# A change to a kernel

A Trainium2 kernel in raw Bass. Each change is traced through the code before it is run; then its result is given, and at the end why.

## The inputs

From the reference program:

~~~python
D_MODEL = 1024
BATCH = 1
SEQ = 256
DEPTH = 2
CHUNK = 64
N_A_LAYERS = DEPTH // 2
N_B_LAYERS = DEPTH - N_A_LAYERS
N_DENSE_LAYERS = (DEPTH + 1) // 2
N_MOE_LAYERS = DEPTH // 2
A_QK_DIM = 64
A_V_DIM = 2 * A_QK_DIM
A_HEADS = D_MODEL // (2 * A_QK_DIM)
A_QK_WIDTH = A_HEADS * 2 * A_QK_DIM
A_V_WIDTH = A_HEADS * A_V_DIM
B_HEAD_DIM = 64
B_Q_HEADS = D_MODEL // B_HEAD_DIM
B_KV_HEADS = 4
B_GROUP = B_Q_HEADS // B_KV_HEADS
WINDOW = 128
WINDOW_CHUNKS = WINDOW // CHUNK
BAND = WINDOW_CHUNKS * CHUNK
N_BUCKETS = 32
MAX_DISTANCE = 128
N_BIAS_HEADS = B_Q_HEADS
D_FF = 2816
N_EXPERTS = 8
TOP_K = 2
D_EXPERT = 3584
Q_BLOCK = 128
MOE_BLOCK = 256
ADA_SCALE = 0.5
EPS = 1e-6
NEG_INF = -1e30
kernel_name = "yoco_diffattn_swa_sink_moe_encoder"
_drawn_inputs = setup_inputs
def setup_inputs(seed: int = 0) -> dict:
    key = jax.random.key(seed)
    ks = iter(jax.random.split(key, 40))
    D = D_MODEL
    def w(shape, fan_in, scale=1.0):
        return jax.random.normal(next(ks), shape, jnp.float32) * (scale * fan_in ** -0.5)
    def gain(shape):
        return 1.0 + 0.05 * jax.random.normal(next(ks), shape, jnp.float32)
    def small(shape, s):
        return s * jax.random.normal(next(ks), shape, jnp.float32)
    return {
        "x": jax.random.normal(next(ks), (BATCH, SEQ, D), jnp.float32),
        "c": jax.random.normal(next(ks), (BATCH, D), jnp.float32),
        "ada_w": w((DEPTH, D, 6 * D), D, ADA_SCALE),
        "ada_b": small((DEPTH, 6 * D), 0.02),
        "norm_attn": gain((DEPTH, D)),
        "norm_ffn": gain((DEPTH, D)),
        "rel_bias": small((N_BUCKETS, N_BIAS_HEADS), 0.5),
        "a_w_qkv": w((N_A_LAYERS, D, 2 * A_QK_WIDTH + A_V_WIDTH), D),
        "a_q_norm": gain((N_A_LAYERS, A_QK_DIM)),
        "a_k_norm": gain((N_A_LAYERS, A_QK_DIM)),
        "a_lambda": small((N_A_LAYERS, 4, A_QK_DIM), 0.1),
        "a_subln": gain((N_A_LAYERS, A_V_DIM)),
        "a_w_o": w((N_A_LAYERS, A_V_WIDTH, D), A_V_WIDTH),
        "kv_ada_w": w((D, 2 * D), D, ADA_SCALE),
        "kv_ada_b": small((2 * D,), 0.02),
        "kv_norm": gain((D,)),
        "kv_w": w((D, 2 * B_KV_HEADS * B_HEAD_DIM), D),
        "kv_k_norm": gain((B_HEAD_DIM,)),
        "b_w_q": w((N_B_LAYERS, D, B_Q_HEADS * B_HEAD_DIM), D),
        "b_q_norm": gain((N_B_LAYERS, B_HEAD_DIM)),
        "b_sinks": small((N_B_LAYERS, B_Q_HEADS), 0.5),
        "b_w_o": w((N_B_LAYERS, B_Q_HEADS * B_HEAD_DIM, D), B_Q_HEADS * B_HEAD_DIM),
        "ffn_w_in": w((N_DENSE_LAYERS, D, 2 * D_FF), D),
        "ffn_w_out": w((N_DENSE_LAYERS, D_FF, D), D_FF),
        "moe_router_w": w((N_MOE_LAYERS, D, N_EXPERTS), D),
        "moe_router_b": small((N_MOE_LAYERS, N_EXPERTS), 0.01),
        "moe_w_in": w((N_MOE_LAYERS, N_EXPERTS, D, 2 * D_EXPERT), D),
        "moe_w_out": w((N_MOE_LAYERS, N_EXPERTS, D_EXPERT, D), D_EXPERT),
    }
def setup_inputs(seed=0):
    import zlib
    import numpy as np
    out = dict(_drawn_inputs(seed))
    spreads = {}
    factors = {'norm_attn': 3.619,
     'a_q_norm': 5.012,
     'a_k_norm': 6.124,
     'a_subln': 2.823,
     'kv_ada_b': 4.77,
     'kv_norm': 3.817,
     'kv_k_norm': 7.118,
     'b_q_norm': 8.0,
     'b_sinks': 8.0,
     'moe_router_b': 13.69}
    for name, (base, spread) in spreads.items():
        noise = np.random.default_rng([zlib.crc32(name.encode()), seed]).standard_normal(out[name].shape)
        drawn = base * np.exp(spread * noise) if base else spread * noise
        out[name] = __import__('jax').numpy.asarray(drawn.astype(out[name].dtype))
    for name, factor in factors.items():
        out[name] = (out[name] * factor).astype(out[name].dtype)
    return out
~~~

## The kernel

This version passes the check below. Parts that the changes do not touch are left out, as marked.

~~~python
import math
from contextlib import ExitStack
from itertools import islice
import concourse.bass as bass
import numpy as np
from concourse import mybir
ALU = mybir.AluOpType
ACT = mybir.ActivationFunctionType
AX = mybir.AxisListType.X
F32 = mybir.dt.float32
F32R = mybir.dt.float32r
I32 = mybir.dt.int32
P = 128
D = 1024
KT = D // P
TB = 2
# ... lines 17 to 20 left out
HEADS = 8
NBIAS = 16
D_FF = 2816
FC = 256
FF_STEPS = D_FF // FC
N_EXP = 8
D_EXP = 3584
EC = 512
E_STEPS = D_EXP // EC
# ... lines 30 to 36 left out
U_FF = U_WO + KT
FF_IN = KT // 2
FF_OUT = FC // P
U_KV = U_FF + FF_STEPS * (FF_IN + FF_OUT)
U_BQ = U_KV + KT // 2
U_BO = U_BQ + KT
U_MOE = U_BO + KT
E_IN = KT
E_OUT = EC // P
E_UNITS = E_IN + E_OUT
MOE_STEPS = N_EXP * E_STEPS
U_END = U_MOE + MOE_STEPS * E_UNITS
MOD0 = (0, 1, 2, 3, 4, 6)
MOD1 = (0, 1, 2, 3, 4, 5)
MODKV = (7, 8)
# ... lines 52 to 64 stand in the diff
SCALE_AT = (17, 19, 21, 23)
# ... lines 66 to 81 left out
DVE_EARLY = len(DVE_PIECES)
DVE_QKV = DVE_PIECES.index((3, 0))
DVE_FF = DVE_EARLY + LATE_PRODUCTS
MOD_READY_EARLY = 6
# ... lines 86 to 92 stand in the diff
    return 16 * (place // RAW_SLOTS + 1)
class Units:
    def __init__(self, first, turn=0, per_turn=0):
        assert per_turn % RAW_SLOTS == 0
        self.first, self.turn, self.per = first, turn, per_turn
    def raw(self, k):
        return ring(self.first + k) % RAW_SLOTS
    def split(self, k):
        return (self.first + k) % SPLIT_SLOTS
    def count(self, k):
        return self.turn * self.per + (self.first + k) if self.per else self.first + k
    def landed(self, k):
        n = 16 * (ring(self.first + k) // RAW_SLOTS + 1)
        return self.turn * (16 * self.per // RAW_SLOTS) + n if self.per else n
class Chain:
    def __init__(self, engine, sem):
        self.engine, self.sem, self.n, self.base = engine, sem, 0, None
# ... lines 110 to 113 left out
def trunk(nc, t):
    ctx = ExitStack()
    with ctx:
        def sb(name, shape, dtype=F32):
            return ctx.enter_context(nc.sbuf_tensor(name, shape, dtype))
        def sem(name):
            return ctx.enter_context(nc.semaphore(name))
# ... lines 121 to 123 left out
        MOD = sb("MOD", [P, 9, D])
        SHR = sb("SHR", [P, 4 * D + NBIAS])
        X = sb("X", [P, TB, D])
        H = sb("H", [P, TB, D])
        HT_HI = sb("HT_HI", [P, KT, TB * P], F32R)
        HT_LO = sb("HT_LO", [P, KT, TB * P], F32R)
# ... lines 130 to 132 left out
        W4 = sb("W4", [P, D])
        S = sb("S", [P, 2, 2, 256])
        CST = sb("CST", [P, CST_COLS])
# ... lines 136 to 144 left out
        ss = sb("ss", [P, TB, 16])
# ... lines 146 to 148 left out
        rt = sb("rt", [P, 8, TB * N_EXP])
        flag = sb("flag", [1, 1], I32)
        tokid = sb("tokid", [P, TB])
# ... lines 152 to 154 left out
        pick = sb("pick", [P, 4, TB * N_EXP])
        PS = ctx.enter_context(nc.psum_tensor("PS", [P, 8, 512], F32))
# ... lines 157 to 159 left out
        ident = CST[:, CST_IDENT:CST_IDENT + P]
        tri = CST[:, CST_TRI:CST_TRI + P]
        iota = CST[:, CST_IOTA:CST_IOTA + P]
# ... lines 163 to 197 left out
        XT_HI = HT_HI[:, 0:4, :].rearrange("p a (b s) -> p (a b) s", b=2)
        XT_LO = HT_LO[:, 0:4, :].rearrange("p a (b s) -> p (a b) s", b=2)
        def f32(ap):
            return ap.bitcast(F32)
# ... lines 202 to 205 left out
        w_used = sem("w_used")
# ... lines 207 to 210 left out
        mod_ready = sem("mod_ready")
# ... lines 212 to 217 left out
        cst_landed = sem("cst_landed")
# ... lines 219 to 247 left out
        attn = {}
# ... lines 249 to 251 left out
        x_new = sem("x_new")
# ... lines 253 to 283 left out
        sc_psum = sem("sc_psum")
# ... lines 285 to 290 stand in the diff
        e_at_psum, e_at_hi, e_at = sem("e_at_psum"), sem("e_at_hi"), sem("e_at")
        ey_ready = sem("ey_ready")
# ... lines 293 to 302 left out
        def overflow_flag(engine):
            engine.wait_ge(flag_ready, 1)
            return engine.value_load(flag[0:1, 0:1], min_val=0, max_val=1)
# ... lines 306 to 445 left out
        def _(pool):
# ... lines 447 to 506 left out
            def moe(p):
                pool.wait_ge(slots_ready, p + 1)
                gathered(XG, H_ROWS, slot_tok[:, 1:2], xg_landed)
                for e in range(N_EXP - 1):
                    if e + 2 < N_EXP:
                        pool.wait_ge(g_psum, N_EXP * p + e + 2)
                        gathered(XG, H_ROWS, slot_tok[:, e + 2:e + 3], xg_landed)
                    pool.wait_ge(ey_ready, N_EXP * p + e + 2)
                    if p and e == 0:
                        for i in range(TB):
                            pool.wait_ge(picked[i], 32)
                    pool.dma_start(Y_ROWS.ap()[e * P:(e + 1) * P, :], Y).then_inc(y_stored, 16)
                    pool.wait_ge(y_stored, 16 * ((N_EXP - 1) * p + e + 1))
                pool.wait_ge(rows_ready, p + 1)
                if p:
                    pool.wait_ge(x_picked, 2 * TB)
                for i in range(TB):
                    for k in range(2):
                        gathered(PICKED[i][k], Y_ROWS, tok_row[:, 2 * i + k:2 * i + k + 1], picked[i])
# ... lines 526 to 534 stand in the diff
        @block.scalar
        def _(act):
# ... lines 537 to 539 left out
            def hi(u, *units):
                for k in units:
                    act.wait_ge(w_landed[u.raw(k)], u.landed(k))
                    if u.first + k >= SPLIT_SLOTS:
                        act.wait_ge(w_used, u.count(k - SPLIT_SLOTS) + 1)
                    nc.scalar.activation(WHI[:, u.split(k), :], WRAW[:, u.raw(k), :], ACT.Copy
                                         ).then_inc(w_hi, 1)
# ... lines 547 to 555 left out
            def load_table(func):
                n = tables[0]
                tables[0] += 1
                nc.scalar.activation(rt[:, 7, n:n + 1], ones[:, 0:1], func)
            roots = [0]
            def root(ap):
                roots[0] += 1
                act.wait_ge(var_ready, roots[0])
                nc.scalar.activation(ap, ap, ACT.Sqrt).then_inc(root_ready, 1)
# ... lines 565 to 568 left out
            def mod_rows(slot, bank, halves_before):
                act.wait_ge(mod_sum, halves_before + 2)
                nc.scalar.activation(MOD[:, slot, :], pair(bank), ACT.Copy).then_inc(mod_ready, 2)
# ... lines 572 to 589 left out
            def attention(a, early=None, between=None):
# ... lines 591 to 613 left out
                                         scale=sm[:, n % S_BUFS, 8:9]).then_inc(sems["o_ready"], 1)
# ... lines 615 to 617 left out
                if a == "A":
                    act.wait_ge(w_used, U_WO)
                    for i in range(TB):
                        nc.scalar.activation(V[:, i, :], pair(4 + 2 * i), ACT.Copy).then_inc(v_copied, 1)
                for n in range(n_all):
# ... lines 623 to 625 left out
                    if n and a == "A":
# ... lines 627 to 640 stand in the diff
            act.dma_start(relb[:, :], t["rel_bias"]).then_inc(toep_in, 16)
            act.dma_start(onehot, t["onehot"]).then_inc(toep_in, 16)
            act.dma_start(X[:, :, :], x_v).then_inc(x_landed, 16)
            act.dma_start(CST[:, :], t["cst"]).then_inc(cst_landed, 16)
# ... lines 645 to 676 left out
            act.wait_ge(w_used, U_QKV + 2 * KT)
# ... lines 678 to 681 left out
            hi(u, 24, 25)
            transposed(4, lambda n: K[:, n // 2, (n % 2) * 512:(n % 2) * 512 + 512], 1, range(0, 4), qkt_psum)
            hi(u, 26, 27)
            load_table(ACT.Exp)
# ... lines 686 to 692 stand in the diff
            ht_his(1, scale=gcol[:, 2:3])
            hi(u, *range(28, 32))
            norm_root(0, 1)
            mod_rows(MOD0[3], 2, 4)
# ... lines 697 to 700 left out
            def f_silu(u, k):
                act.wait_ge(w_used, u.count(k) + 1)
# ... lines 703 to 723 left out
            f_silu(Units(U_FF), FF_IN - 1)
# ... lines 725 to 738 stand in the diff
            act.wait_ge(w_used, U_BQ)
            for i in range(TB):
                nc.scalar.activation(KV[:, i, :], PS[:, 4 + i, :], ACT.Copy).then_inc(kv_copied, 1)
# ... lines 742 to 755 left out
            act.wait_ge(w_used, U_BO)
# ... lines 757 to 761 left out
            nc.scalar.activation(wr_hi[:, :], wr[:, :], ACT.Copy).then_inc(wr_hi_ready, 1)
            norm_root(0, 5)
            hi(u, *range(16, 19))
# ... lines 765 to 783 stand in the diff
                    act.wait_ge(w_used, u.count(k) + 1)
                    nc.scalar.activation(ESIL, PS[:, 0, :], ACT.Silu).then_inc(e_silu, 1)
# ... lines 786 to 807 stand in the diff
                act.wait_ge(selt_psum, p + 1)
                nc.scalar.activation(SELT, PS[:, 7, 0:TB * P], ACT.Copy).then_inc(selt_ready, 1)
                with act.Fori(2, E_STEPS - 1) as j:
# ... lines 811 to 818 stand in the diff
        @block.vector
        def _(dve):
# ... lines 821 to 824 left out
            def lo(u, *units):
                for k in units:
                    dve.wait_ge(w_hi, u.count(k) + 1)
                    V_.tensor_tensor(WLO[:, u.split(k), :], WRAW[:, u.raw(k), :],
                                     f32(WHI[:, u.split(k), :]), ALU.subtract).then_inc(w_lo, 1)
# ... lines 830 to 936 left out
                                     bc(sm[:, n % S_BUFS, 8:10], 64), ALU.mult).then_inc(sems["o_ready"], 1)
# ... lines 938 to 962 left out
            V_.tensor_reduce(neglam[:, 0:2], lv[:, :, 0, :], axis=AX, op=ALU.add).then_inc(sq_read, 1)
# ... lines 964 to 966 left out
            V_.tensor_scalar(nx[:, :, 1:2], nx[:, :, 0:1], 1.0 / D, EPS, ALU.mult, ALU.add).then_inc(var_ready, 1)
# ... lines 968 to 970 left out
# ... lines 971 to 976 stand in the diff
# ... lines 977 to 980 left out
            dve.wait_ge(ada_pe, len(EARLY_PE))
# ... lines 982 to 992 left out
            def lo_and_products(k, n):
                lo(u, k)
                for piece in islice(rest, n):
                    early_product(piece)
# ... lines 997 to 1005 left out
            chain(V_.tensor_scalar(gcol[:, 2:3], gcol[:, 2:3], 1.0 - LAM_INIT, None, ALU.mult))
            def heads_of(ap, h):
                return ap.rearrange("p (h d) -> p h d", h=h)
# ... lines 1009 to 1019 stand in the diff
            dve.wait_ge(bias_landed, 16 * TOEP_HEADS)
            dve.wait_ge(bias_masked, 1)
            biased("A", 0)
# ... lines 1023 to 1063 left out
            def f_pair(it):
                u = Units(first + it * RAW_SLOTS)
                for b in range(2):
# ... lines 1067 to 1070 left out
                    lo(u, 6 * b + 4, 6 * b + 5)
                    late_products(FF_PRODUCTS[it * 2 + b] - 4)
# ... lines 1073 to 1083 stand in the diff
            residual(1, MOD0[5])
            for i in range(TB):
# ... lines 1086 to 1091 stand in the diff
                norm(i, MOD1[1], MOD[:, MOD1[0], :], 4)
            u = Units(U_BQ)
            lo(u, 0, 1)
# ... lines 1095 to 1120 left out
            V_.tensor_tensor(wr_lo[:, :], wr[:, :], f32(wr_hi[:, :]), ALU.subtract).then_inc(wr_ready, 1)
            dve.wait_ge(mod_ready, MOD_READY_EARLY + 2 * (LATE_SCALE_F + 1))
            fold(MOD1[4], MOD[:, MOD1[4], :], 5)
            dve.wait_ge(block_out, 4)
# ... lines 1125 to 1146 stand in the diff
            shape4 = [P, TB, N_EXP, N_EXP]
            above = W4[:, 0:128].rearrange("p (i e f) -> p i e f", i=TB, e=N_EXP)
            equal = W4[:, 128:256].rearrange("p (i e f) -> p i e f", i=TB, e=N_EXP)
# ... lines 1150 to 1168 left out
            V_.tensor_scalar(flag[:, :], small[0:1, 6:7], float(P), None, ALU.is_gt).then_inc(flag_ready, 1)
            def moe(p):
                steps0 = MOE_STEPS * p
                if p:
                    V_.tensor_scalar(rt[:, 5, :], rt[:, 5, :], -float(P), None, ALU.add).then_inc(pos_next, 1)
                    dve.wait_ge(pos_next, 1)
                for e in range(N_EXP):
# ... lines 1176 to 1185 stand in the diff
                    chain(V_.scalar_tensor_tensor(valid3, expert, float(N_EXP - 1), valid3, ALU.is_lt, ALU.mult))
# ... lines 1187 to 1193 stand in the diff
                        chain(V_.tensor_reduce(small[:, 8 + 2 * k:10 + 2 * k], part3, axis=AX, op=ALU.add))
# ... lines 1195 to 1200 stand in the diff
                                                  small[:, 8 + 2 * k + i:9 + 2 * k + i])
# ... lines 1202 to 1205 left out
                def selw():
                    e = N_EXP - 1
                    for i in range(TB):
                        V_.tensor_scalar(SELW[:, i, :], iota, pos[:, i, e:e + 1], wt[:, i, e:e + 1],
                                         ALU.is_equal, ALU.mult).then_inc(selw_ready, 1)
                def add_picked(n):
# ... lines 1212 to 1217 left out
                    V_.scalar_tensor_tensor(X[:, i, :], PICKED[i][k], tok_w[:, 2 * i + k:2 * i + k + 1], X[:, i, :],
                                            ALU.mult, ALU.add).then_inc(x_picked, 1)
                def slots():
                    dve.wait_ge(slots_psum, p + 1)
                    V_.tensor_copy(slot_tok[:, :], PS[:, 7, 0:N_EXP]).then_inc(slots_ready, 1)
                def y(e, last):
                    dve.wait_ge(w_used, last)
# ... lines 1225 to 1230 stand in the diff
                                     f32(XT_HI.rearrange("p k s -> p (k s)")), ALU.subtract).then_inc(xt_ready, 1)
                def act(s):
                    dve.wait_ge(e_silu, s + (steps0 + 1))
                    V_.tensor_tensor(EACT, ESIL, PS[:, 1, :], ALU.mult).then_inc(e_act, 1)
# ... lines 1235 to 1247 stand in the diff
                def steps(e, before=None):
                    turn = e * E_STEPS
                    step(Units(base, turn, E_UNITS) if not isinstance(e, int) else Units(base + turn * E_UNITS),
                         turn + 1, before)
                    with dve.Fori(1, E_STEPS - 1) as j:
                        step(Units(base, turn + j, E_UNITS), j + (turn + 1))
                def turn_over(e):
                    xt(e + 1)
                    last = e * E_STEPS + (E_STEPS - 1)
# ... lines 1257 to 1270 stand in the diff
                    turn_over(e)
                e = N_EXP - 1
                turn = e * E_STEPS
# ... lines 1274 to 1285 left out
                for half in range(2):
                    cols = slice(half * 512, half * 512 + 512)
                    V_.tensor_tensor(Y[:, cols], PS[:, 3 + half, :], MOD[:, MOD1[5], cols], ALU.mult
                                     ).then_inc((ey_half, ey_ready)[half], 1)
                for half in range(2):
                    cols = slice(half * 512, half * 512 + 512)
                    for i in range(TB):
# ... lines 1293 to 1301 stand in the diff
        @block.tensor
        def _(pe):
# ... lines 1304 to 1311 left out
            def block_products(u, k, i, bank):
                s, rows = u.split(k), slice(i * P, i * P + P)
# ... lines 1314 to 1344 left out
            def ht_transposes(src, parts):
                for i, half, ready, count in parts:
                    pe.wait_ge(ready, count)
                    for k in range(4 * half, 4 * half + 4):
                        at = (k % 2) * 256 + i * P
# ... lines 1350 to 1361 left out
            def keep_clock(bank, count):
                for _ in range(count):
                    mm(PS[:, bank, :], HT_HI[:, 0, 0:P], HT_HI[:, 0:2, :].rearrange("p k s -> p (k s)"))
# ... lines 1365 to 1385 left out
            def logits(a, *ns):
                sems = attn[a]
                for n in ns:
# ... lines 1389 to 1391 left out
                    for m in range(2):
                        rows = slice(m * 64, m * 64 + 64)
# ... lines 1394 to 1399 left out
            def attention(a, ahead):
                sems = attn[a]
                def transposes(n):
# ... lines 1403 to 1409 left out
                    for m in range(1 if a == "A" else 2):
                        for kt in range(i + 1):
                            at = m * 256 + kt * P
# ... lines 1413 to 1419 left out
                        pe.wait_ge(sems["o_ready"], n)
# ... lines 1421 to 1435 left out
                for n in range(n_all):
# ... lines 1437 to 1443 left out
                    if n:
                        products(n - 1)
                    if a == "A":
                        scale_pieces(n)
                if a == "B":
                    pe.wait_ge(sems["biased"], n_all)
                    ht_transposes(Q, [(0, half, sems["o_ready"], HEADS) for half in range(2)])
                products(n_all - 1)
# ... lines 1452 to 1456 left out
            pe.wait_ge(cst_landed, 16)
# ... lines 1458 to 1465 left out
            def early_piece(c, k):
# ... lines 1467 to 1469 left out
                for half in range(2):
                    done = mm(PS[:, 4 + half, :], condT[:, k:k + 1].broadcast_to([P, P]),
# ... lines 1472 to 1479 left out
            def mod_sums(used, slot, bank):
                pe.wait_ge(ada_used, used)
                for half in range(2):
                    mm(PS[:, bank + half, :], ones, MOD[:, slot, half * 512:half * 512 + 512]
                       ).then_inc(mod_sum, 1)
# ... lines 1485 to 1537 left out
            def f_out(u, k0, c, start, stop):
                split_ready(u, k0)
                s = u.split(k0)
                for i in range(TB):
                    rows = slice(c * 256 + i * P, c * 256 + i * P + P)
# ... lines 1543 to 1577 left out
            for i in range(TB):
                for c in range(2):
                    split_ready(u, c)
                    s, rows = u.split(c), slice(c * 256 + i * P, c * 256 + i * P + P)
# ... lines 1582 to 1585 left out
                    if i:
                        last.then_inc(w_used, 1)
                if i == 0:
# ... lines 1589 to 1598 stand in the diff
            for k in range(KT // 2):
                split_ready(u, k)
                pe.wait_ge(ht_lo, 12 + k + 1)
                s = u.split(k)
                for kt in range(2):
                    cols, kk = slice(kt * 512, kt * 512 + 512), 2 * k + kt
                    for i in range(TB):
                        rows = slice(i * P, i * P + P)
                        last = split_mm(PS[:, 4 + i, :], HT_HI[:, kk, rows], HT_LO[:, kk, rows], WHI[:, s, cols],
# ... lines 1608 to 1613 stand in the diff
                pe.wait_ge(kdup_ready, 4)
                for b in range(2):
                    for j in (2 * b, 2 * b + 1):
                        for i in range(TB):
                            at = (j % 2) * 256 + i * P
# ... lines 1619 to 1628 left out
                logits("B", 0, 1)
            project_by_block(Units(U_BQ), 4, 16,
                             {(0, 1): kbt_transposes, (1, 5): first_queries, (1, 6): first_logits})
            logits("B", 2)
            attention("B", 3)
            ht_transposes(Q, [(1, half, attn["B"]["o_ready"], HEADS + 4 * half + 4) for half in range(2)])
            project_by_block(Units(U_BO), 4, 20, {})
            ht_transposes(H, h_parts(5, BLOCKS[:2]))
            pe.wait_ge(x_new, 6)
            mod_sums(DVE_FF + KT, LATE_SLOTS[LATE_GATE_F], 6)
# ... lines 1639 to 1641 left out
            for k in range(KT):
                pe.wait_ge(ht_lo, 24 + k // 2 + 1)
                e = slice(k * N_EXP, (k + 1) * N_EXP)
                last = split_mm(PS[0:N_EXP, 4, 0:TB * P], wr_hi[:, e], wr_lo[:, e], HT_HI[:, k, :], HT_LO[:, k, :],
                                k == 0, k == KT - 1)
            last.then_inc(r_by_expert, 1)
            pe.wait_ge(r_sbuf, 1)
            for i in range(TB):
                last = nc.tensor.transpose(PS[:, 5, i * N_EXP:(i + 1) * N_EXP], by_expert[:, i * P:(i + 1) * P],
                                           ident[0:N_EXP, 0:N_EXP])
            last.then_inc(r_logits, 1)
            pe.wait_ge(mask_ready, 1)
            m0, m1 = rt[:, 2, 0:N_EXP], rt[:, 2, N_EXP:2 * N_EXP]
            mm(PS[:, 6, 0:8], tri, m0)
            mm(PS[:, 6, 8:16], ones, m0, True, False)
            mm(PS[:, 6, 8:16], tri, m1, False, True)
            mm(PS[:, 6, 16:24], ones, m0, True, False)
            mm(PS[:, 6, 16:24], ones, m1, False, True).then_inc(pos_psum, 1)
            def moe(p):
                steps0 = MOE_STEPS * p
                pe.wait_ge(sel_ready, TB * N_EXP * p + TB)
                def gather_first():
                    for k in range(KT):
# ... lines 1665 to 1671 stand in the diff
                        for i in range(TB):
                            last = mm(PS[:, 7, e:e + 1], SEL[:, e, i, :], tokid[:, i:i + 1], i == 0, i == 1)
                    last.then_inc(slots_psum, 1)
                def gather(e):
                    pe.wait_ge(xg_landed, e * 16 + 16 * (N_EXP - 1) * p)
                    for k in range(KT):
                        last = nc.tensor.transpose(PS[:, 5 + k // 4, (k % 4) * P:(k % 4) * P + P],
                                                   XG[:, k * P:(k + 1) * P], ident)
                    last.then_inc(g_psum, 1)
                def e_in(u, ks):
                    for k in ks:
                        split_ready(u, k)
                        s = u.split(k)
                        start, stop = k == 0, k == KT - 1
                        gate, up = slice(0, 512), slice(512, 1024)
                        xh, xl = XT_HI[:, k, :], XT_LO[:, k, :]
                        mm(PS[:, 0, :], xh, WHI[:, s, gate], start, False)
                        mm(PS[:, 0, :], xh, WLO[:, s, gate], False, False)
                        mm(PS[:, 1, :], xh, WHI[:, s, up], start, False)
                        mm(PS[:, 1, :], xh, WLO[:, s, up], False, False)
                        mm(PS[:, 0, :], xl, WHI[:, s, gate], False, stop)
                        last = mm(PS[:, 1, :], xl, WHI[:, s, up], False, stop)
                        last.then_inc(w_used, 1)
# ... lines 1695 to 1699 left out
                def e_out(u, k0, s, start, stop):
                    pe.wait_ge(e_at, s + (steps0 + 1))
                    for c in range(4):
                        split_ready(u, k0 + c)
                        slot, rows = u.split(k0 + c), slice(c * P, (c + 1) * P)
# ... lines 1705 to 1709 left out
                        last.then_inc(w_used, 1)
                def step(u, s, start, stop, e=None):
                    pe.wait_ge(e_act, s + steps0)
                    e_in(u, range(0, 4))
                    e_transposes(s - 1)
                    e_in(u, range(4, 8))
                    if start:
                        pe.wait_ge(ey_ready, e + (N_EXP * p + 1))
# ... lines 1718 to 1745 stand in the diff
                e_transposes(MOE_STEPS - 1)
                e_out(u, 0, MOE_STEPS - 1, False, True)
                pe.wait_ge(selt_ready, p + 1)
                for half in range(2):
                    pe.wait_ge((ey_half, ey_ready)[half], (p + 1, N_EXP * (p + 1) + 1)[half])
# ... lines 1751 to 1758 stand in the diff
_INS = ["x", "c", "ada_w", "ada_b", "norm_attn", "norm_ffn", "rel_bias", "a_w_qkv", "a_q_norm", "a_k_norm",
# ... lines 1760 to 1797 left out
~~~

## The check

Each version is built for the chip and then run in the instruction-level simulator with its race detector on. The run must end, and the outputs must be finite and agree with the reference within bounds. A version can fail by a data race, a semaphore race, a deadlock, NaN or inf, wrong values, a read of memory that it has not written, or a refusal by the build. The simulator fills memory that was never written with NaN and refuses most reads of bytes that still belong to an earlier tile.

## Change 1, to the kernel above

~~~diff
--- before.py
+++ after.py
@@ -52,13 +52,13 @@
 ADA_EARLY = 3
 LATE_SLOTS = MODKV + (MOD0[5],) + MOD1
 LATE_SHIFT_F, LATE_SCALE_F, LATE_GATE_F = 6, 7, 8
-FF_PRODUCTS = (6, 6, 6, 6, 6, 6, 7, 7, 7, 7)
+FF_PRODUCTS = (7, 7, 7, 7, 7, 7, 6, 6, 6, 4)
 FF_SUMS = {2: 0, 3: 1, 4: 2, 6: 3, 7: 4, 9: 5}
 LATE_PRODUCTS = (LATE_SCALE_F + 1) * KT
 assert sum(FF_PRODUCTS) == LATE_PRODUCTS
 CST_IDENT, CST_TRI, CST_IOTA, CST_ONES, CST_LOWER = 0, 128, 256, 384, 512
 CST_COLS = 512 + N_EXP * N_EXP
-EARLY_PE = ((0, 3), (0, 6), (0, 7))
+EARLY_PE = ((0, 3), (0, 7))
 SCALE_F0 = 4
 SCALE_PE = tuple((SCALE_F0, k) for k in range(4, KT))
 GATE_AT = tuple(range(4, 20, 2))
@@ -86,7 +86,7 @@
 TOEP_COPIES = 32
 TOEP_HEADS = P // TOEP_COPIES
 BIAS_COLS = 2 * P + 1
-SCALE_STEPS = (((0, None), (1, 4), (3, 5), (4, 6), (6, 7)), ((9, None), (10, 4), (11, 5), (12, 6), (14, 7)))
+SCALE_STEPS = (((0, None), (1, 4), (3, 5), (4, 6), (6, 7)), ((8, None), (9, 4), (10, 5), (11, 6), (12, 7)))
 def ring(unit):
     return PLACE[unit] if unit < U_MOE else len(RING) + unit - U_MOE
 def landed_at(place):
@@ -285,6 +285,9 @@
         picked = [sem(f"picked{i}") for i in range(TB)]
         sel_ready = sem("sel_ready")
         g_psum = sem("g_psum")
+        g_half = sem("g_half")
+        xt_first = sem("xt_first")
+        xt_half = sem("xt_half")
         xt_hi = sem("xt_hi")
         xt_ready = sem("xt_ready")
         e_silu, e_act = sem("e_silu"), sem("e_act")
@@ -526,9 +529,9 @@
             for i in range(TB):
                 pool.wait_ge(h_ready, 20 + 2 * (i + 1))
                 pool.dma_start(H_ROWS.ap()[i * P:(i + 1) * P, :], H[:, i, :]).then_inc(h_stored, 16)
-            over = overflow_flag(pool)
             pool.wait_ge(h_stored, 16 * TB)
             moe(0)
+            over = overflow_flag(pool)
             with pool.If(over > 0):
                 moe(1)
                 pool.nop()
@@ -627,14 +630,15 @@
                         copy_o(n - 1)
                     if n == 1 and a == "B":
                         transposed(10, lambda n: Q[:, 1, n * 512:n * 512 + 512], 3, (6, 7), qkt_psum)
-                    if n == 8 and a == "A":
+                    if n == 7 and a == "A":
                         row_half(0)
-                    if n == 13:
+                    if n == 9 and a == "A":
+                        act.wait_ge(attn["A"]["o_ready"], HEADS)
+                        o_squares(0)
+                    if n == 14:
                         load_table(ACT.Sqrt)
-                        if a == "A":
-                            act.wait_ge(attn["A"]["o_ready"], HEADS)
-                            o_squares(0)
                 if a == "A":
+                    root(ss[:, 0, 0:8])
                     copy_o(n_all - 1)
             def o_squares(i):
                 nc.scalar.activation(MOD[:, i, :], Q[:, i, :], ACT.Square).then_inc(sq_ready, 1)
@@ -686,7 +690,6 @@
             attention("A")
             act.wait_ge(attn["A"]["o_ready"], TB * HEADS)
             o_squares(1)
-            root(ss[:, 0, 0:8])
             row_half(1)
             mod_rows(MOD0[2], 4, 2)
             root(ss[:, 1, 0:8])
@@ -725,14 +728,15 @@
             first = U_FF + FF_IN
             for it in range((FF_STEPS - 1) // 2):
                 f_pair(it)
+            u = Units(U_KV - FF_OUT)
+            hi(u, 0, 1)
             f_at(FF_STEPS)
-            u = Units(U_KV - FF_OUT)
-            hi(u, *range(0, 6))
+            hi(u, *range(2, 6))
             load_table(ACT.Sqrt)
             norm_root(0, 3)
             mod_rows(LATE_SLOTS[LATE_SHIFT_F], 0, 2 * (ADA_EARLY + LATE_SHIFT_F))
             norm_root(1, 4)
-            mod_rows(LATE_SLOTS[LATE_SCALE_F], 2, 2 * (ADA_EARLY + LATE_SCALE_F))
+            mod_rows(LATE_SLOTS[LATE_SCALE_F], 6, 2 * (ADA_EARLY + LATE_SCALE_F))
             ht_his(3)
             u = Units(U_BQ)
             hi(u, 0, 1)
@@ -765,19 +769,24 @@
             norm_root(1, 6)
             mod_rows(LATE_SLOTS[LATE_GATE_F], 6, 2 * (ADA_EARLY + LATE_GATE_F))
             ht_his(6)
-            hi(u, *range(19, 22))
-            load_table(ACT.Exp)
+            hi(u, 19)
             act.wait_ge(r_by_expert, 1)
             nc.scalar.activation(by_expert, PS[0:N_EXP, 4, 0:TB * P], ACT.Copy).then_inc(r_sbuf, 1)
+            load_table(ACT.Exp)
+            hi(u, 20, 21)
             act.wait_ge(r_shift, 1)
             nc.scalar.activation(rt[:, 3, :], rt[:, 3, :], ACT.Exp).then_inc(r_exp, 1)
             load_table(ACT.Silu)
             def moe(p):
                 steps0 = MOE_STEPS * p
-                def xt(e, last=None):
+                def xt_of_first():
+                    for half, done in enumerate((g_half, g_psum)):
+                        act.wait_ge(done, (p if half == 0 else N_EXP * p) + 1)
+                        nc.scalar.activation(XT_HI[:, 4 * half:4 * half + 4, :].rearrange("p k s -> p (k s)"),
+                                             PS[:, 5 + half, :], ACT.Copy).then_inc((xt_first, xt_hi)[half], 1)
+                def xt(e, last):
                     act.wait_ge(g_psum, e + (N_EXP * p + 1))
-                    if not isinstance(e, int):
-                        act.wait_ge(w_used, last)
+                    act.wait_ge(w_used, last)
                     nc.scalar.activation(XT_HI.rearrange("p k s -> p (k s)"), pair(5), ACT.Copy
                                          ).then_inc(xt_hi, 1)
                 def silu(u, k):
@@ -786,22 +795,30 @@
                 def at(s):
                     act.wait_ge(e_at_psum, s + (steps0 + 1))
                     nc.scalar.activation(AT_HI[:, :], PS[:, 2, :], ACT.Copy).then_inc(e_at_hi, 1)
-                def step(u, s):
-                    hi(u, *range(0, 7))
+                def step(u, s, split=0):
+                    hi(u, *range(split, 7))
                     at(s - 1)
                     hi(u, *range(7, 12))
                     silu(u, 7)
+                def turn_over(e):
+                    last = e * E_STEPS + (E_STEPS - 1)
+                    u = Units(base, last, E_UNITS) if not isinstance(e, int) else Units(base + last * E_UNITS)
+                    xt(e + 1, u.count(-E_OUT))
+                    step(u, e * E_STEPS + E_STEPS)
                 base = U_MOE + p * MOE_STEPS * E_UNITS
-                xt(0)
+                xt_of_first()
                 hi(Units(base), *range(0 if p else 6, 8))
                 base += E_IN
+                hi(Units(base), *range(0, 5))
                 silu(Units(base), -1)
-                with act.Fori(0, N_EXP - 1) as e:
+                step(Units(base), 1, 5)
+                with act.Fori(1, E_STEPS - 1) as j:
+                    step(Units(base, j, E_UNITS), j + 1)
+                turn_over(0)
+                with act.Fori(1, N_EXP - 1) as e:
                     with act.Fori(0, E_STEPS - 1) as j:
                         step(Units(base, e * E_STEPS + j, E_UNITS), e * E_STEPS + j + 1)
-                    u = Units(base, e * E_STEPS + (E_STEPS - 1), E_UNITS)
-                    xt(e + 1, u.count(-E_OUT))
-                    step(u, e * E_STEPS + E_STEPS)
+                    turn_over(e)
                 e = N_EXP - 1
                 step(Units(base + e * E_STEPS * E_UNITS), e * E_STEPS + 1)
                 step(Units(base + (e * E_STEPS + 1) * E_UNITS), e * E_STEPS + 2)
@@ -811,8 +828,8 @@
                     step(Units(base, e * E_STEPS + j, E_UNITS), j + (e * E_STEPS + 1))
                 hi(Units(base + (MOE_STEPS - 1) * E_UNITS), *range(0, 4))
                 at(MOE_STEPS - 1)
+            moe(0)
             over = overflow_flag(act)
-            moe(0)
             with act.If(over > 0):
                 moe(1)
                 act.nop()
@@ -971,6 +988,10 @@
             chain(V_.reciprocal(nx[:, :, 1:2], nx[:, :, 1:2]))
             dve.wait_ge(mod_sum, 2)
             fold(MOD0[1], pair(6), 1)
+            dve.wait_ge(cst_landed, 16)
+            chain(V_.tensor_tensor(MOD[:, 5, 0:P], ident, iota, ALU.mult))
+            chain(V_.tensor_reduce(tokid[:, 0:1], MOD[:, 5, 0:P], axis=AX, op=ALU.add))
+            V_.tensor_scalar(tokid[:, 1:2], tokid[:, 0:1], float(P), None, ALU.add).then_inc(ey_ready, 1)
             for n in range(KT + 2, 2 * KT - len(EARLY_PE)):
                 early_product(n)
             dve.wait_ge(toep_mm, NBIAS // TOEP_HEADS)
@@ -1009,11 +1030,15 @@
             for i in range(TB):
                 head_norm(i, 1, 16, 64, W4[:, :], [(heads_of(Q[:, i, :], 16), heads_of(pair(4 + 2 * i), 16), 0, 16)],
                           qk_norm)
-            for k in range(14, 20):
-                lo_and_products(k, (k in GATE_AT) + (k in SCALE_AT))
-            for i in range(TB):
+            def k_norm(i):
                 head_norm(i, 3, 16, 64, W4[:, :], [(heads_of(K[:, i, :], 16), heads_of(pair(2 * i), 16), 0, 16)],
                           qk_norm)
+            for k in range(14, 18):
+                lo_and_products(k, (k in GATE_AT) + (k in SCALE_AT))
+            k_norm(0)
+            lo(u, 18)
+            k_norm(1)
+            lo_and_products(19, (18 in GATE_AT) + (19 in SCALE_AT))
             for k in range(20, 24):
                 lo_and_products(k, k in SCALE_AT)
             lo(u, 24, 25)
@@ -1073,11 +1098,12 @@
                     f_act(it * 2 + (b + 2))
             for it in range((FF_STEPS - 1) // 2):
                 f_pair(it)
+            u = Units(U_KV - FF_OUT)
+            lo(u, 0, 1)
             f_at(FF_STEPS)
-            u = Units(U_KV - FF_OUT)
-            lo(u, *range(0, 6))
             dve.wait_ge(mod_ready, MOD_READY_EARLY + 2 * LATE_SHIFT_F)
             fold(MODKV[1], MOD[:, MODKV[1], :], 3)
+            lo(u, 2)
             dve.wait_ge(block_out, 2)
             residual(0, MOD0[5])
             dve.wait_ge(w_used, U_KV)
@@ -1086,6 +1112,7 @@
                 rms(i, 5 + i)
                 norm(i, MODKV[1], MOD[:, MODKV[0], :], 3)
             ht_los(3)
+            lo(u, 3, 4, 5)
             fold(MOD1[1], MOD[:, MOD1[1], :], 4)
             dve.wait_ge(ht_psum, 16)
             for i in range(TB):
@@ -1125,22 +1152,18 @@
             residual(0, MOD1[2])
             rms(0, 7)
             norm(0, MOD1[4], MOD[:, MOD1[3], :], 5)
-            lo(u, 16)
             dve.wait_ge(w_used, U_MOE)
             residual(1, MOD1[2])
-            lo(u, 17)
+            lo(u, 16)
             rms(1, 8)
             norm(1, MOD1[4], MOD[:, MOD1[3], :], 5)
-            lo(u, 18)
+            lo(u, 17)
             ht_los(6)
-            lo(u, *range(19, 22))
+            lo(u, 18, 19)
             def tok_e(n):
                 return rt[:, n, :].rearrange("p (i e) -> p i e", i=TB)
             logits, rank, mask, ex, wt, pos = (tok_e(n) for n in range(6))
             small = rt[:, 6, :]
-            chain(V_.tensor_tensor(W4[:, 256:384], ident, iota, ALU.mult))
-            chain(V_.tensor_reduce(tokid[:, 0:1], W4[:, 256:384], axis=AX, op=ALU.add))
-            V_.tensor_scalar(tokid[:, 1:2], tokid[:, 0:1], float(P), None, ALU.add).then_inc(ey_ready, 1)
             dve.wait_ge(r_logits, 1)
             chain(V_.tensor_tensor(logits, PS[:, 5, 0:16].rearrange("p (i e) -> p i e", i=TB),
                                    rb[:, :].unsqueeze(1).broadcast_to([P, TB, N_EXP]), ALU.add))
@@ -1176,10 +1199,12 @@
                     for i in range(TB):
                         V_.tensor_scalar(SEL[:, e, i, :], iota, pos[:, i, e:e + 1], mask[:, i, e:e + 1],
                                          ALU.is_equal, ALU.mult).then_inc(sel_ready, 1)
+                if not p:
+                    lo(Units(U_BQ), 20, 21)
+                rank2, wt2, pos2 = rt[:, 1, :], rt[:, 4, :], rt[:, 5, :]
+                at, share, part, valid = pick[:, 0, :], pick[:, 1, :], pick[:, 2, :], pick[:, 3, :]
+                at3, part3, valid3 = (v.rearrange("p (i e) -> p i e", i=TB) for v in (at, part, valid))
                 def rows():
-                    rank2, wt2, pos2 = rt[:, 1, :], rt[:, 4, :], rt[:, 5, :]
-                    at, share, part, valid = pick[:, 0, :], pick[:, 1, :], pick[:, 2, :], pick[:, 3, :]
-                    at3, part3, valid3 = (v.rearrange("p (i e) -> p i e", i=TB) for v in (at, part, valid))
                     expert = iota[:, 0:N_EXP].unsqueeze(1).broadcast_to([P, TB, N_EXP])
                     chain(V_.tensor_scalar(valid, pos2, 0.0, None, ALU.is_ge))
                     chain(V_.scalar_tensor_tensor(valid, pos2, float(P), valid, ALU.is_lt, ALU.mult))
@@ -1187,7 +1212,8 @@
                     chain(V_.scalar_tensor_tensor(at3, expert, float(P), pos, ALU.mult, ALU.add))
                     chain(V_.tensor_tensor(at, at, valid, ALU.mult))
                     chain(V_.tensor_tensor(share, wt2, valid, ALU.mult))
-                    for k in range(2):
+                def rows_of(*ks):
+                    for k in ks:
                         chain(V_.scalar_tensor_tensor(part, rank2, float(k), share, ALU.is_equal, ALU.mult))
                         chain(V_.tensor_reduce(small[:, 12 + 2 * k:14 + 2 * k], part3, axis=AX, op=ALU.add))
                         chain(V_.scalar_tensor_tensor(part, rank2, float(k), at, ALU.is_equal, ALU.mult))
@@ -1195,6 +1221,7 @@
                         for i in range(TB):
                             chain(V_.tensor_copy(tok_w[:, 2 * i + k:2 * i + k + 1],
                                                  small[:, 12 + 2 * k + i:13 + 2 * k + i]))
+                def row_numbers():
                     for k in range(2):
                         for i in range(TB):
                             last = V_.tensor_copy(tok_row[:, 2 * i + k:2 * i + k + 1],
@@ -1225,6 +1252,13 @@
                     if not isinstance(e, int) or e or p:
                         dve.wait_ge(y_stored, e * 16 + 16 * (N_EXP - 1) * p)
                     V_.tensor_tensor(Y, pair(3), MOD[:, MOD1[5], :], ALU.mult).then_inc(ey_ready, 1)
+                def xt_of_first():
+                    for half, done in enumerate((xt_first, xt_hi)):
+                        dve.wait_ge(done, (p if half == 0 else N_EXP * p) + 1)
+                        ks = slice(4 * half, 4 * half + 4)
+                        V_.tensor_tensor(XT_LO[:, ks, :].rearrange("p k s -> p (k s)"), PS[:, 5 + half, :],
+                                         f32(XT_HI[:, ks, :].rearrange("p k s -> p (k s)")), ALU.subtract
+                                         ).then_inc((xt_half, xt_ready)[half], 1)
                 def xt(e):
                     dve.wait_ge(xt_hi, e + (N_EXP * p + 1))
                     V_.tensor_tensor(XT_LO.rearrange("p k s -> p (k s)"), pair(5),
@@ -1235,13 +1269,13 @@
                 def at_lo(s):
                     dve.wait_ge(e_at_hi, s + (steps0 + 1))
                     V_.tensor_tensor(AT_LO[:, :], PS[:, 2, :], f32(AT_HI[:, :]), ALU.subtract).then_inc(e_at, 1)
-                def step(u, s, before=None):
+                def step(u, s, before=None, split=0):
                     if before is not None:
                         lo(u, *range(0, 5))
                         y(before, u.count(0))
                         lo(u, 5, 6)
                     else:
-                        lo(u, *range(0, 7))
+                        lo(u, *range(split, 7))
                     at_lo(s - 1)
                     lo(u, *range(7, 12))
                     act(s)
@@ -1257,14 +1291,23 @@
                     step(Units(base, last, E_UNITS) if not isinstance(e, int) else Units(base + last * E_UNITS),
                          last + 1)
                 base = U_MOE + p * MOE_STEPS * E_UNITS
-                xt(0)
-                slots()
+                xt_of_first()
                 lo(Units(base), *range(0 if p else 6, 8))
                 base += E_IN
+                lo(Units(base), *range(0, 5))
                 act(0)
-                rows()
-                selw()
-                steps(0)
+                slots()
+                step(Units(base), 1, None, 5)
+                for j in range(1, E_STEPS - 1):
+                    step(Units(base + j * E_UNITS), j + 1)
+                    if j == 1:
+                        rows()
+                    elif j in (2, 3):
+                        rows_of(j - 2)
+                    elif j == 4:
+                        row_numbers()
+                    else:
+                        selw()
                 turn_over(0)
                 with dve.Fori(1, N_EXP - 1) as e:
                     steps(e, e - 1)
@@ -1293,9 +1336,9 @@
                         dve.wait_ge(sc_psum, 2 * TB * p + TB * half + i + 1)
                         V_.tensor_tensor(X[:, i, cols], X[:, i, cols], PS[:, SCATTER[i] + half, :], ALU.add
                                          ).then_inc(out_ready, 1)
-            over = overflow_flag(dve)
             dve.wait_ge(mod_ready, MOD_READY_EARLY + 2 * (LATE_GATE_F + 1))
             moe(0)
+            over = overflow_flag(dve)
             with dve.If(over > 0):
                 moe(1)
                 dve.nop()
@@ -1589,10 +1632,10 @@
                     last.then_inc(block_out, 1)
             pe.wait_ge(mod_ready, MOD_READY_EARLY + 2 * LATE_SHIFT_F)
             mod_sums(DVE_FF - KT, LATE_SLOTS[LATE_SHIFT_F], 0)
-            mod_sums(DVE_FF, LATE_SLOTS[LATE_SCALE_F], 2)
-            pe.wait_ge(mod_ready, MOD_READY_EARLY + 2 * (LATE_SCALE_F + 1))
+            pe.wait_ge(x_new, 4)
+            mod_sums(DVE_FF, LATE_SLOTS[LATE_SCALE_F], 6)
+            pe.wait_ge(mod_ready, MOD_READY_EARLY + 2 * (LATE_SHIFT_F + 1))
             ht_transposes(H, h_parts(3, BLOCKS[:2]))
-            pe.wait_ge(x_new, 4)
             keep_clock(6, 8)
             ht_transposes(H, h_parts(3, BLOCKS[2:]))
             u = Units(U_KV)
@@ -1608,6 +1651,7 @@
                                         WLO[:, s, cols], kk == 0, kk == KT - 1)
                 last.then_inc(w_used, 1)
             ht_transposes(H, h_parts(4))
+            pe.wait_ge(mod_ready, MOD_READY_EARLY + 2 * (LATE_SCALE_F + 1))
             pe.wait_ge(kv_copied, TB)
             def kbt_transposes():
                 pe.wait_ge(ht_lo, 20)
@@ -1665,7 +1709,8 @@
                         out = PS[:, 5 + k // 4, (k % 4) * P:(k % 4) * P + P]
                         for i in range(TB):
                             last = mm(out, H[:, i, k * P:(k + 1) * P], SEL[:, 0, i, :], i == 0, i == 1)
-                    last.then_inc(g_psum, 1)
+                        if k % 4 == 3:
+                            last.then_inc((g_half, g_psum)[k // 4], 1)
                 def slots():
                     pe.wait_ge(sel_ready, TB * N_EXP * (p + 1))
                     for e in range(N_EXP):
@@ -1718,28 +1763,37 @@
                     e_out(u, 8, s - 1, start, stop)
                 base = U_MOE + p * MOE_STEPS * E_UNITS
                 gather_first()
+                pe.wait_ge(xt_half, p + 1)
+                e_in(Units(base), range(0, 4))
+                pe.wait_ge(xt_ready, N_EXP * p + 1)
+                e_in(Units(base), range(4, 8))
                 slots()
-                pe.wait_ge(xt_ready, N_EXP * p + 1)
-                e_in(Units(base), range(0, 8))
                 base += E_IN
                 def expert(e):
-                    if not (isinstance(e, int) and e == N_EXP - 1):
+                    if not isinstance(e, int):
                         gather(e + 1)
                     turn = e * E_STEPS
                     u = Units(base, turn, E_UNITS) if not isinstance(e, int) else Units(base + turn * E_UNITS)
                     step(u, turn + 1, True, False, e)
-                    if isinstance(e, int):
+                    if isinstance(e, int) and e == 0:
+                        gather(1)
+                    elif isinstance(e, int):
                         pe.wait_ge(selw_ready, TB * (p + 1))
                         for i in range(TB):
                             last = nc.tensor.transpose(PS[:, 7, i * P:(i + 1) * P], SELW[:, i, :], ident)
                         last.then_inc(selt_psum, 1)
                     with pe.Fori(1, E_STEPS - 1) as j:
                         step(Units(base, turn + j, E_UNITS), j + (turn + 1), False, False)
-                with pe.Fori(0, N_EXP - 1) as e:
+                def turn_over(e):
+                    pe.wait_ge(xt_ready, e + (N_EXP * p + 2))
+                    last = e * E_STEPS + (E_STEPS - 1)
+                    u = Units(base, last, E_UNITS) if not isinstance(e, int) else Units(base + last * E_UNITS)
+                    step(u, e * E_STEPS + E_STEPS, False, True)
+                expert(0)
+                turn_over(0)
+                with pe.Fori(1, N_EXP - 1) as e:
                     expert(e)
-                    pe.wait_ge(xt_ready, e + (N_EXP * p + 2))
-                    u = Units(base, e * E_STEPS + (E_STEPS - 1), E_UNITS)
-                    step(u, e * E_STEPS + E_STEPS, False, True)
+                    turn_over(e)
                 e = N_EXP - 1
                 expert(e)
                 u = Units(base + (MOE_STEPS - 1) * E_UNITS)
@@ -1751,8 +1805,8 @@
                     cols = slice(half * 512, half * 512 + 512)
                     for i in range(TB):
                         mm(PS[:, SCATTER[i] + half, :], SELT[:, i * P:(i + 1) * P], Y[:, cols]).then_inc(sc_psum, 1)
+            moe(0)
             over = overflow_flag(pe)
-            moe(0)
             with pe.If(over > 0):
                 moe(1)
                 pe.nop()
~~~

### Trace

1. Diff in order.
 - Constants: FF_PRODUCTS reshuffled, EARLY_PE loses (0, 6), SCALE_STEPS second half starts at 8.
 - New semaphores g_half, xt_first, xt_half.
 - Pool: overflow_flag after moe(0).
 - ACT attention: row_half(0) at n=7, o_squares(0) at n=9 (MOD slot 0), table load at 14, root(ss[:, 0]) before the last copy_o.
 - ACT feed-forward: hi 0,1 before f_at. LATE_SCALE_F row now copied from banks 6/7 instead of 2/3.
 - ACT router: hi and table loads reordered.
 - ACT moe: first XT_HI by halves from banks 5 and 6; expert 0 peeled.
 - DVE: tokid built early through MOD[:, 5, 0:128]; k_norm interleaved; lo reordered; rows split; XT_LO by halves.
 - PE: LATE_SCALE_F sums into banks 6/7, x_new wait moved up, mod_ready wait lowered before the transposes and the full one placed after `ht_transposes(H, h_parts(4))`.
 - PE moe: halves, slots after the first e_in, gather(1) after step 1, expert 0 peeled.

2. Counts. FF_PRODUCTS: 6·7 + 3·6 + 4 = 64. LATE_PRODUCTS = (7 + 1)·8 = 64, so the assert holds. The smallest argument to late_products is 4 − 4 = 0, which is harmless. In the Q/K stretch, unit 18's gate product moves to the call for unit 19: `(18 in GATE_AT) + (19 in SCALE_AT)` = 2. The old calls for 18 and 19 gave 1 + 1, so the total agrees.

3. EARLY_PE with two entries: the DVE loop is range(10, 14), four products instead of three, taking over the piece PE dropped. `dve.wait_ge(ada_pe, len(EARLY_PE))` follows the constant. The PE loop over the pieces is left out.

4. tokid early. `dve.wait_ge(cst_landed, 16)` precedes the reads of ident and iota. Slot 5 belongs to MOD1[5], a late slot, and each step there is chained. The increment of ey_ready still occurs once, so moe's `ey_ready >= e + 1` keeps its offset. What else touches slot 5 early is left out.

5. Does root(ss[:, 0]) before `copy_o(n_all - 1)` close a cycle? root waits for var_ready from DVE. Whether DVE forms that variance before it needs the last head's copy lies in left-out lines. This stays undecided. At n=9, copy_o(8) has just been issued, so `o_ready >= 8` needs only heads 0 to 7, whose copies are already issued.

6. The late modulation sums. PE now issues:
 `mod_sums(DVE_FF - KT, LATE_SLOTS[LATE_SHIFT_F], 0)`,
 `pe.wait_ge(x_new, 4)`,
 `mod_sums(DVE_FF, LATE_SLOTS[LATE_SCALE_F], 6)`,
 `pe.wait_ge(mod_ready, MOD_READY_EARLY + 2 * (LATE_SHIFT_F + 1))`,
 `ht_transposes(H, h_parts(3, BLOCKS[:2]))`,
 `keep_clock(6, 8)`.
 The second mod_sums writes banks 6 and 7. The wait value is 6 + 2·7 = 20, met by the shift row's copy. The scale row's copy brings it to 22. x_new 4 protects the residual's earlier reads before the sums overwrite these banks.

7. ACT issues: norm_root(0, 3), mod_rows(shift, 0), norm_root(1, 4), `mod_rows(LATE_SLOTS[LATE_SCALE_F], 6, ...)`, ht_his(3). The last mod_rows reads `pair(6)`, banks 6 and 7, and raises mod_ready to 22. What keeps keep_clock behind that read? Its body is `for _ in range(count): mm(PS[:, bank, :], HT_HI[:, 0, 0:P], ...)`: eight writes to the whole of bank 6 and no wait. The waits before it are 20 on mod_ready and those of the transposes.

8. Could the H waits imply the copy? DVE runs rms(0), norm(0), rms(1), norm(1). Taking BLOCKS[:2] as token block 0, PE needs only norm(0). At that time ACT may still stand in norm_root(1, 4), waiting for rms(1)'s variance, which DVE issues after norm(0). If BLOCKS[:2] included block 1, norm(1) would need the root of norm_root(1, 4), but ACT's scale copy comes after that root and before no signal that norm(1) waits for. DVE's fold(MOD1[1]) comes after ht_los(3), which follows later transposes, so it orders nothing before keep_clock. Either reading leaves the scale copy unordered with keep_clock.

9. The first suspicion in step 8 therefore stands. Before the change, the sums went to banks 2/3 and PE waited for 22 before the transposes, so bank 6 was free and the copy had finished. Now the wait for 22 stands after `ht_transposes(H, h_parts(4))`, behind keep_clock. PE's writes to bank 6 and ACT's read of it have no ordering semaphore. The Trainium skill's PSUM page says TensorE writing and ScalarE reading one bank × quadrant together raise PSUM_COLLISION, with wrong data for the reader. If PE runs first, the scale row's lower half is replaced by clock-keeping products. The detector meets the unordered pair either way.

10. Moe first half. PE writes bank 5, then g_half, then bank 6, then g_psum. ACT reads bank 5 after g_half and 6 after g_psum. DVE subtracts after xt_first and xt_hi. PE waits `xt_half >= p + 1` before units 0-3 and `xt_ready >= 1` before units 4-7. gather(1) writes banks 5/6 after that xt_ready wait. The halves are closed.

11. slots writes bank 7 after e_in and signals slots_psum. DVE takes it after act(0), which needs only e_silu, so no cycle arises: PE's step 1 waits for e_act 1, already issued before. DVE's unrolled j = 1..5 covers rows, rows_of(0), rows_of(1), row_numbers, selw; E_STEPS is 7, so range(1, 6) has exactly five trips.

12. overflow_flag after moe(0): flag is rt-independent storage and the printed moe code does not rewrite it. ACT's XT_HI overwrite for expert 1 waits on w_used through `u.count(-E_OUT)`, past the earlier e_in reads.

13. Weighing: step 5 is possible but hidden. Step 9 rests on printed lines: bank 6 written by keep_clock while ACT's copy of the scale row from bank 6 is ordered by nothing. Finite matmul products make NaN unlikely, and the race detector should report first. The forecast is a data race on PSUM bank 6.

Verdict before the run: it fails with a data race (chance of passing: 6 in 100).

### Result

The version failed with a data race.

~~~text
PsumBankConflict: PSUM bank conflict (core 0): Activation READ(PS) and the earlier PE WRITE(PS) both use PSUM bank 6, partitions 0-31, and nothing orders them: the earlier instruction is PE instruction #1482 and engine Activation is only synchronized with PE instructions through #1466.
Prior Instruction I-8045 :  PE Matmult out=[dt.float32@PS_set+3072:[[4096, 128], [1, 512]]] in=[dt.float32r@HT_HI_set:[[2048, 128], [1, 512]], dt.float32r@HT_HI_set:[[2048, 128], [1, 128]]] start_tensor_calc=True stop_tensor_calc=True tile_size=(128, 128) tile_position=(0, 0) 
Current Instruction I-2218 : ACT Activation out=[dt.float32@MOD_set+4096:[[9216, 128], [1, 1024]]] in=[dt.float32@PS_set+3072:[[4096, 128], [1, 1024]], 0, 1, 0] func=ActivationFunctionType.Copy  update:S[mod_ready]+=2
~~~

## Trying a fix

Step 9 found it: PE #1482 (I-8045) is a product of `keep_clock(6, 8)`, while I-2218 is ACT's scale-row copy into MOD slot 4, ordered only after PE #1466. The repair must wait for `mod_ready` 22 ahead of `keep_clock`; waiting there still leaves the first H transposes early.

~~~diff
--- before.py
+++ after.py
@@ -1637,4 +1637,5 @@
             pe.wait_ge(mod_ready, MOD_READY_EARLY + 2 * (LATE_SHIFT_F + 1))
             ht_transposes(H, h_parts(3, BLOCKS[:2]))
+            pe.wait_ge(mod_ready, MOD_READY_EARLY + 2 * (LATE_SCALE_F + 1))
             keep_clock(6, 8)
             ht_transposes(H, h_parts(3, BLOCKS[2:]))
@@ -1652,5 +1653,4 @@
                 last.then_inc(w_used, 1)
             ht_transposes(H, h_parts(4))
-            pe.wait_ge(mod_ready, MOD_READY_EARLY + 2 * (LATE_SCALE_F + 1))
             pe.wait_ge(kv_copied, TB)
             def kbt_transposes():
~~~

The count 22 is reached only when ACT has copied banks 6 and 7, so all eight products follow that read. ACT reaches the copy through `norm_root(1, 4)`, which needs DVE's second variance and likely nothing from the later transposes, so no cycle should arise. Later PE work inherits the wait. The remaining risk is a second fault in the mixture-of-experts part, which the stopped run never reached; its printed waits and counts look closed. Chance of passing: 83 in 100.

The patched version passed the check.

The run confirms that waiting for 22 before `keep_clock(6, 8)` orders Activation's copy ahead of the products, without a deadlock; it was not run on a chip. The patch cures the fault. The first H transposes still need only 20. The second ones, previously free to overlap the copy, now follow it. The `Units(U_KV)` products wait for `ht_lo`, and Activation issues `ht_his(3)` only after the copy, so they likely followed it already; the bodies of `ht_his` and `ht_los` are left out. The try's "must" is too strict: putting the sums back in banks 2 and 3 would also remove this pair. The later wait, which the patch drops, is implied by PE's program order. That the copy needs nothing from later transposes was likely by left-out lines; the pass bears it out.

## Why change 1 failed

The deciding rule is in the message: two engines that use the same bank and partitions need an order, even where the written values are never read. The PSUM page agrees, by bank × quadrant.

Before the change, the scale sums went to banks 2 and 3 and PE waited for 22 before `keep_clock(6, 8)`. Either one kept the clock products off that copy.

On a chip the result could be wrong: overlap raises `PSUM_COLLISION` with wrong data for the reader, and matmuls that land before the copy destroy the row's first 512 columns. How often the chip's timing does this is not run.

The trace in hindsight. The forecast was right. Steps 6, 7 and 9 decided it and hold.

Recounts agree: 42 + 18 + 4 = 64 products, range(10, 14) with four trips, and five unrolled trips for j = 1 to 5.

Step 5 left open whether the earlier `root(ss[:, 0, 0:8])` closes a cycle, and step 4 what else touches MOD slot 5. Both rested on left-out lines. The patched version keeps both edits and passed, so the simulator found no deadlock or race there. Step 8 guessed the meaning of BLOCKS[:2] but tested both readings.

To carry over. When a PSUM result moves to other banks, or a wait on its evacuation is lowered or moved later, list every access to its banks, by any engine, that nothing orders against the result's write or its evacuation, including clock-keeping matmuls whose result nobody reads.
